# A change to a kernel

A Trainium2 kernel in raw Bass. Each change is traced through the code before it is run; then its result is given, and at the end why.

## The inputs

From the reference program:

~~~python
D_MODEL = 1024
BATCH = 1
SEQ = 512
DEPTH = 2
N_MIXERS = 2
RMS_EPS = 1e-6
ROPE_THETA = 10000.0
Q_BLOCK = 128
MAX_POS_OFFSET = 4096
DA_HEADS = 8
DA_QK_DIM = 64
DA_V_DIM = 2 * DA_QK_DIM
DA_WIDTH = DA_HEADS * DA_V_DIM
MLA_HEADS = 8
MLA_Q_LORA = 384
MLA_KV_LORA = 256
MLA_NOPE = 128
MLA_ROPE = 64
MLA_V = 128
MLA_WIDTH = MLA_HEADS * MLA_V
MLA_IN = MLA_Q_LORA + MLA_KV_LORA + MLA_ROPE + MLA_WIDTH
DEPTH_2 = 1
D_MIX = D_MODEL
HEAD_DIM = 64
D_ATTN = D_MIX // 2
N_HEADS = D_ATTN // HEAD_DIM
D_CONV = D_MIX - D_ATTN
D_IN = 3 * D_ATTN + 2 * D_CONV
CONV_WIDTH = 31
DILATED_BRANCHES = ((128, 1), (512, 4), (2048, 16))
ATTN_BLOCK = 128
N_GROUPS = 4
EXPERTS_PER_GROUP = 8
N_EXPERTS = N_GROUPS * EXPERTS_PER_GROUP
TOP_K_INNER = 2
D_EXPERT = D_MODEL // 2
MOE_BLOCK = 256
NORM_EPS = 1e-6
N_MOD = 6
_drawn_inputs = setup_inputs
def setup_inputs(seed=0):
    out = dict(first_inputs(seed))
    for name, value in second_inputs(seed + 1).items():
        if name != "x":
            out[name + "_2"] = value
    return out
def setup_inputs(seed=0):
    import zlib
    import numpy as np
    out = dict(_drawn_inputs(seed))
    spreads = {}
    factors = {'norm_g0': 4.371,
     'lam_q1': 4.156,
     'lam_k1': 5.876,
     'lam_q2': 8.0,
     'lam_k2': 8.0,
     'subln_g': 5.071,
     'ada_b1': 3.972,
     'norm_g1': 7.307,
     'q_a_norm_g': 8.0,
     'kv_a_norm_g': 6.588,
     'b_mod_2': 4.143,
     'g_norm1_2': 8.0,
     'conv_b_2': 8.0,
     'conv_ln_g_2': 8.0,
     'conv_ln_b_2': 8.0,
     'g_norm2_2': 4.768,
     'b_router_group_2': 5.712,
     'b_router_expert_2': 8.0}
    for name, (base, spread) in spreads.items():
        noise = np.random.default_rng([zlib.crc32(name.encode()), seed]).standard_normal(out[name].shape)
        drawn = base * np.exp(spread * noise) if base else spread * noise
        out[name] = __import__('jax').numpy.asarray(drawn.astype(out[name].dtype))
    for name, factor in factors.items():
        out[name] = (out[name] * factor).astype(out[name].dtype)
    return out
~~~

## The kernel

This version passes the check below. Parts that the changes do not touch are left out, as marked.

~~~python
import math
from contextlib import ExitStack
import numpy as np
import concourse.bass as bass
from concourse import mybir
F32 = mybir.dt.float32
I32 = mybir.dt.int32
ALU = mybir.AluOpType
ACT = mybir.ActivationFunctionType
AX = mybir.AxisListType
P = 128
T = 512
TT = T // P
D = 1024
KT = D // P
W = 512
# ... lines 17 to 21 left out
Q_LORA, KV_LORA, NOPE, ROPE, MLA_V = 384, 256, 128, 64, 128
MLA_SCALE = (NOPE + ROPE) ** -0.5
ALIBI_DIM = 64
# ... lines 25 to 28 left out
EXPERTS = GROUPS * PER_GROUP
FF = 512
FT = FF // P
WIDE, NARROW = 64, 32
FIXED, BIG, MIDDLE = 3, 7, 7
SMALL = EXPERTS - FIXED - BIG - MIDDLE
ROWS_OF = [WIDE] * FIXED + [2 * WIDE] * BIG + [WIDE] * MIDDLE + [NARROW] * SMALL
FIRST_ROW = [sum(ROWS_OF[:r]) for r in range(EXPERTS)]
# ... lines 37 to 39 left out
PAIRS_OUT_AT = 3
GATED = ((0, slice(0, T // 2)), (1, slice(0, T // 2)), (0, slice(T // 2, T)), (1, slice(T // 2, T)), (2, slice(0, T)), (3, slice(0, T)))
OVER = 16
# ... lines 43 to 48 stand in the diff
SLOT = 4
WIDE_ROWS = sum(ROWS_OF[:EXPERTS - SMALL])
N_WIDE = WIDE_ROWS // WIDE
# ... lines 52 to 60 left out
K_IDENT, K_UPPER, K_ONES, K_INV = 0, 128, 256, 384
K_IOTA4, K_IOTA32, K_SLOTS = 385, 389, 421
# ... lines 63 to 66 left out
K_COLS = K_TOKEN + TT
# ... lines 68 to 92 left out
class Steps:
    def __init__(self, eng, sem):
        self.eng, self.sem, self.n = eng, sem, 0
# ... lines 96 to 99 left out
    def settle(self, n=None):
        n = self.n if n is None else n
        if n > 0:
            self.eng.wait_ge(self.sem, n)
# ... lines 104 to 120 left out
def fused_kernel(nc, a, out, xs, ys, table):
    with ExitStack() as ctx:
        def sb(name, shape, dt=F32):
            return ctx.enter_context(nc.sbuf_tensor(name, shape, dt))
        def sem(name):
            return ctx.enter_context(nc.semaphore(name))
# ... lines 127 to 139 left out
        k_sb = sb("k_sb", [P, K_COLS])
# ... lines 141 to 143 left out
        norm_row = sb("norm_row", [P, D])
        mix = sb("mix", [P, 3, W])
        probsT = sb("probsT", [P, 2, W])
# ... lines 147 to 155 left out
        aff = [sb(f"aff{i}", [P, 8]) for i in range(4)]
# ... lines 157 to 167 left out
        score_banks = ctx.enter_context(nc.psum_tensor("score_banks", [P, 4, W], F32))
        psum = [score_banks[:, i, :] for i in range(4)]
        psum += [ctx.enter_context(nc.psum_tensor(f"bank{i}", [P, W], F32)) for i in range(4, 8)]
        ident = k_sb[:, K_IDENT:K_IDENT + P]
# ... lines 172 to 178 left out
        C_tok, D_tok = tok(bufC), tok(bufD)
# ... lines 180 to 186 left out
        NE = EXPERTS
        logits, by_e = route_buf(TT, GROUPS + NE), [route_buf(TT, NE) for _ in range(4)]
        masked, hit, cand, mask_v = by_e
# ... lines 190 to 194 left out
        best_at, place = route_buf(2 * TT), route_buf(2 * TT)
        SHARED = 4 * NE + 1
        shared, table_rows = route_buf(SHARED), route_buf(SHARED)
        item_cmp = route_buf(OVER, NE)
        over_f = route_buf(OVER + 2)
# ... lines 200 to 206 stand in the diff
            buf, lo = (bufD, 2048) if n < 10 else (bufB, 3072) if n < 20 else (bufD, 0)
            return buf[:, lo + n % 2 * W:lo + (n % 2 + 1) * W]
        def summed(n):
            return n if n > 0 else 1
        def c_loads():
            return [(silu_c[:, 8 * n:8 * n + 8], a[name][0].rearrange("(p k) -> p k", p=P)) for n, name in enumerate(("c", "c_2"))]
        def first_loads():
            return [(k_sb[:, :], a["constants"]), (bufE[:, 0:T].bitcast(I32), a["positions"].to_broadcast([P, T]))]
        def table_loads():
            loads = []
            rows = lambda name: (a[name][0] if len(a[name].shape) == 2 else a[name]).rearrange("(r c) -> r c", c=P)
# ... lines 218 to 246 left out
        act_filled, act_freed = sem("act_bank_filled"), sem("act_bank_freed")
        tr_filled, tr_freed = sem("transposed_bank_filled"), sem("transposed_bank_freed")
        dve_filled, dve_freed = sem("dve_bank_filled"), sem("dve_bank_freed")
        act_step, dve_step, pool_step = sem("act_step"), sem("dve_step"), sem("pool_step")
# ... lines 251 to 254 left out
        xn_ready, x_ready = sem("xn_ready"), sem("x_ready")
# ... lines 256 to 273 left out
        rows_zeroed = sem("row_buffers_zeroed")
# ... lines 275 to 281 left out
        onehot_ready, order_ready = sem("onehot_ready"), sem("expert_order_ready")
        xs_out, slots_out = sem("normed_rows_stored"), sem("slots_scattered")
        first_slots_in, slots_in = sem("first_slots_loaded"), sem("slots_loaded")
        over_slots_in = [sem(f"further_slots_loaded{m}") for m in range(2)]
        select_ready, summed_up, sum_taken = sem("selection_ready"), sem("results_summed"), sem("results_taken")
# ... lines 287 to 293 stand in the diff
        by_bank = lambda name: [sem(f"{name}_{j}") for j in "ab"]
        gu_done, down_done = by_bank("gate_up_done"), by_bank("down_done")
        hT_done, hT_copied = by_bank("h_transposed"), by_bank("h_transposed_copied")
        sg_ready, h_ready, y_ready = by_bank("silu_gate_ready"), by_bank("h_ready"), by_bank("y_ready")
        out_done = sem("out_stored")
        xg_scaled = sem("rows_scaled")
# ... lines 300 to 339 left out
        e_gu = [slots[:, p * 3 * 4096:(p * 3 + 2) * 4096].rearrange("p (m k n) -> p m k n", m=2, k=KT) for p in range(2)]
# ... lines 341 to 343 left out
        xg = [bufD[:, q * D:(q + 1) * D] for q in range(2)]
# ... lines 345 to 347 left out
        BANK_K = 4
        def xgT(q, rows):
            return (mix[:, 0, 0:KT * rows] if q == 0 else norm_row[:, 0:KT * rows]).rearrange("p (k s) -> p k s", k=KT)
# ... lines 351 to 357 left out
        tokens_256 = k_sb[:, K_UPPER:K_UPPER + 256]
        select = [[probsT[:, 1, 0:256], probsT[:, 1, 256:W]], [sinT[:, 256:T], flat(w_scaled)[:, 0:256]]]
        gates = {WIDE: cosT[:, :], NARROW: sinT[:, 0:256]}
        late_gate = probs[:, 3, :]
# ... lines 362 to 375 left out
        class Plan:
# ... lines 377 to 379 left out
            def add(self, rank):
                n, rows = len(self.items), ROWS_OF[rank]
                p, size, late = n % 3, min(rows, WIDE), n - (EXPERTS - LATE_ITEMS)
# ... lines 383 to 386 left out
                for lo in range(0, rows, size):
                    self.bank = 1 - self.bank
                    if late < 0:
                        buffers = range(3) if size == WIDE else range(3, 5)
                        buffer = min(buffers, key=lambda m: self.stores[m])
                        pieces.append(Piece(self.bank, lo, size, self.used[self.bank], buffer, self.stores[buffer]))
                        self.stores[buffer] += 1
                    else:
                        pieces.append(Piece(self.bank, lo, size, self.used[self.bank], 1 + late, self.stores[1 + late],
# ... lines 396 to 402 stand in the diff
                self.items.append(Item(n, p, n % 2, rank, rows, row_ids, pieces, self.loads[p], self.row_loads[n % 2],
                                       free_bank, free_after))
        plan = Plan()
        for rank in range(FIXED):
            plan.add(rank)
        for i in range(BIG):
            for rank in (FIXED + i, FIXED + BIG + MIDDLE + 2 * i, FIXED + BIG + i, FIXED + BIG + MIDDLE + 2 * i + 1):
                plan.add(rank)
        plan.add(EXPERTS - 1)
        items = plan.items
        late_pieces = [it.pieces[0] for it in items[-LATE_ITEMS:]]
        LATE_ROWS = NARROW * LATE_ITEMS
        assert sorted(it.rank for it in items) == list(range(EXPERTS))
# ... lines 416 to 427 left out
        SUMS = 2 * TT
# ... lines 429 to 444 left out
        def _(sp):
            n, halves = 0, 0
            for what, unit in order:
                if what == "outputs":
                    sp.wait_ge(og_ready, TT)
                    continue
                if what == "unit":
                    assert stream[n] == unit
                    if n >= RING:
                        sp.wait_ge(unit_used, n - RING + 1)
                    for dst, src in unit_parts(n):
                        sp.dma_start(dst, src).then_inc(w_in[n % RING], 16)
# ... lines 457 to 459 left out
                for half in range(2):
                    if halves >= 2:
                        sp.wait_ge(mod_used, halves - 1)
                    sp.dma_start(mod_half[halves % 2], src[:, 4 * half:4 * half + 4, :]).then_inc(mod_in[halves % 2], 16)
# ... lines 464 to 470 stand in the diff
            def load_ahead(p, j):
                w = (wg_d, wu_d, wd_d)[j]
                dst = e_gu[p][:, j] if j < 2 else e_down[p]
                sp.dma_start(dst, w[p].rearrange(("(p k) n -> p k n", "(k p) n -> p k n")[j == 2], p=P)).then_inc(e_in[p][j], 16)
            n_dense = len(stream)
            assert [n % RING for n in range(n_dense - RING, n_dense)] == [2, 0, 1]
            sp.wait_ge(unit_used, n_dense - 2)
            load_ahead(0, 2)
            sp.wait_ge(mod_used, halves)
            load_ahead(1, 0)
            sp.wait_ge(og_ready, 3 * TT)
# ... lines 482 to 484 left out
            sp.wait_ge(unit_used, n_dense - 1)
            load_ahead(0, 0)
            sp.wait_ge(unit_used, n_dense)
            load_ahead(0, 1)
            sp.wait_ge(xn_ready, 4 * TT)
# ... lines 490 to 496 stand in the diff
            for it in items[FIXED:]:
                load_expert(it, sp.value_load(order_ids[0:1, it.rank:it.rank + 1], min_val=0, max_val=EXPERTS - 1))
            sp.wait_ge(over_ready, 1)
            n_pairs = sp.value_load(over_ids[0:1, OVER + 1:OVER + 2], min_val=0, max_val=OVER // 2)
            sp.wait_ge(results_added, TT)
            with sp.If(n_pairs > 0), sp.Fori(0, n_pairs) as j:
                for it in further_items(j):
                    load_expert(it, sp.value_load(over_ids[0:1, bass.ds(it.rank, 1)], min_val=0, max_val=EXPERTS - 1))
            for tt in range(TT):
                sp.wait_ge(prod_ready, tt + 1)
                sp.dma_start(out[0][tt * P:(tt + 1) * P, :], bufA[:, tt * D:(tt + 1) * D]).then_inc(out_done, 16)
            sp.wait_ge(out_done, 16 * TT)
        @block.tensor
        def _(pe):
# ... lines 511 to 514 left out
            mm = nc.tensor.matmul
# ... lines 516 to 522 left out
            def every_8th(row, k):
                return row.rearrange("p (q k) -> p k q", k=KT)[:, k, :]
            def reduce_every_8th(half):
# ... lines 526 to 528 left out
                for k in range(KT):
                    last = mm(bank[64 * half:64 * half + 64, k:k + 1], every_8th(mod_acc(n), k), ones[:, 0:1], start=True, stop=True)
                last.then_inc(dve_filled, 1)
                reduced[0] += 1
            def reduce_columns():
# ... lines 534 to 536 left out
                for j in range(4):
                    last = mm(bank[:, j:j + 1], mod_acc(n)[:, j * P:(j + 1) * P], ones[:, 0:1], start=True, stop=True)
                last.then_inc(dve_filled, 1)
                reduced[0] += 1
            def reduce_row():
# ... lines 542 to 544 left out
                mm(bank[:, :], ones, mod_acc(n), start=True, stop=True).then_inc(dve_filled, 1)
                reduced[0] += 1
            def transposes(banks, filled, pieces):
                bank = banks.claim(pe)
                for i, piece in enumerate(pieces):
                    last = nc.tensor.transpose(bank[:, i * P:(i + 1) * P], piece, ident)
                last.then_inc(filled, 1)
            def norm_tile(n, t, cols=lambda row, k: row[:, k * P:(k + 1) * P]):
                pe.wait_ge(xn_ready, TT * n + t + 1)
# ... lines 554 to 557 left out
            def features(w, lo, kts, src, banks, filled, cols=slice(0, T)):
                bank = banks.claim(pe)
                for k in range(kts):
                    last = mm(bank[:, cols], w[:, k, lo:lo + P], src[:, k, cols],
                              start=(k == 0), stop=(k == kts - 1))
                last.then_inc(filled, 1)
            def tokens(rhs, cols, kts, src, t, banks, filled):
                bank = banks.claim(pe)
                for k in range(kts):
                    last = mm(bank[:, 0:cols], src[:, k, t * P:(t + 1) * P], rhs(k), start=(k == 0), stop=(k == kts - 1))
                last.then_inc(filled, 1)
# ... lines 569 to 587 left out
            def attention(base, score, width, weights, ready, pv, splits, out, begin, beside):
# ... lines 589 to 594 left out
                def flip(i):
                    pe.wait_ge(ready, base[1] + i + 1)
                    transposes(tr_banks, tr_filled, [weights(i)[:, j * P:(j + 1) * P] for j in range(width(i // HEADS) // P)])
                    freed_at.append(tr_banks.n)
                def output(i):
                    pe.wait_ge(tr_freed, freed_at[i])
                    bank = pv_banks.claim(pe)
                    pv(bank, i // HEADS, i % HEADS, probsT[:, i % 2, :]).then_inc(pv_filled, 1)
# ... lines 603 to 615 left out
            def attention_pairs(rows_ready, base, scores_of, width, output_of, out, between=None, begun=False):
# ... lines 617 to 620 left out
                def flip(i):
                    for c in range(2):
                        pe.wait_ge(rows_ready, base + 2 * i + c + 1)
                        rows = probs[:, 2 * (i % 2) + c, :]
                        transposes(tr_banks, tr_filled, [rows[:, j * P:(j + 1) * P] for j in range(width(i // 4) // P)])
                    freed_at.append(tr_banks.n)
# ... lines 627 to 649 left out
            def row_unit():
# ... lines 651 to 653 left out
                for k in range(KT):
                    last = mm(bank[0:1, :], silu_c[:, k:k + 1], unit_view(1)[:, k, :], start=(k == 0), stop=(k == KT - 1))
                last.then_inc(tr_filled, 1)
                pe.wait_ge(row_copied, 1)
                bank = dve_banks.claim(pe)
                for j in range(4):
                    last = mm(bank[:, j:j + 1], mod_acc(1)[0:1, j * P:(j + 1) * P], ones[0:1, 0:1], start=True, stop=True)
                last.then_inc(dve_filled, 1)
# ... lines 662 to 725 left out
            def pv_heads(bank, t, h, pT):
                for j in range(TT):
                    last = mm(bank[:, 0:P], pT[:, j * P:(j + 1) * P], C_tok[:, j, h * P:(h + 1) * P],
# ... lines 729 to 788 left out
            def scores1(banks, t, pair):
                for c, bank in enumerate(banks):
                    mm(bank[:, :], hT[:, 2 * pair + c, t * P:(t + 1) * P], A8[:, 2 * pair + c, :], start=True, stop=False)
                for c, bank in enumerate(banks):
                    r = slice(ROPE * c, ROPE * c + ROPE)
                    mm(bank[:, :], E5[r, pair, t * P:(t + 1) * P], E5[r, 4, :], start=False, stop=True).then_inc(act_filled, 1)
            def output1(bank, t, pair, pTs):
                for c, pT in enumerate(pTs):
                    h = 2 * pair + c
                    for j in range(TT):
                        last = mm(bank[:, c * P:(c + 1) * P], pT[:, j * P:(j + 1) * P], C_tok[:, j, h * P:(h + 1) * P],
# ... lines 800 to 821 left out
            mm(bank[:, 0:R], ones, w_shift[:, :], start=True, stop=True).then_inc(dve_filled, 1)
# ... lines 823 to 829 left out
            def scores2(banks, t, pair):
                n = P * (t + 1)
                for c, bank in enumerate(banks):
                    r = slice(ALIBI_DIM * c, ALIBI_DIM * (c + 1))
                    mm(bank[:, 0:n], A8[r, pair, t * P:(t + 1) * P], A8[r, 4 + pair, 0:n], start=True, stop=True).then_inc(act_filled, 1)
# ... lines 835 to 851 left out
            def output2(bank, t, pair, pTs):
                for j in range(t + 1):
                    for c, pT in enumerate(pTs):
                        lo = (2 * pair + c) * ALIBI_DIM
                        last = mm(bank[c * ALIBI_DIM:(c + 1) * ALIBI_DIM, 0:P], v2[:, j, lo:lo + ALIBI_DIM], pT[:, j * P:(j + 1) * P],
# ... lines 857 to 865 left out
            for lo, hi in ((0, TT - 1), (TT - 1, TT)):
# ... lines 867 to 869 left out
                for k in range(KT):
                    last = mm(bank[0:R, cols], w_scaled[:, k, :], hT[:, k, cols], start=(k == 0), stop=(k == KT - 1))
                last.then_inc(act_filled, 1)
            bank = dve_banks.claim(pe)
            for t in range(TT):
                pe.wait_ge(logitsT_ready, 1 if t < TT - 1 else 2)
                last = nc.tensor.transpose(bank[:, t * R:(t + 1) * R], logitsT[:, t * P:(t + 1) * P], ident[0:R, 0:R])
            last.then_inc(dve_filled, 1)
# ... lines 878 to 880 left out
            flat = lambda rows: rows.rearrange("p t e -> p (t e)")
            mm(bank[:, 0:n], upper, flat(mask_v), start=True, stop=False)
            pe.wait_ge(mask_ready, 2)
# ... lines 884 to 895 stand in the diff
                pe.wait_ge(xg_in[it.q], 16 * it.row_loads)
                pe.wait_ge(xgT_ready, it.n)
                pe.sem_inc(pe_passed, 1)
                for k in range(KT):
                    col = k % BANK_K * it.rows
# ... lines 901 to 921 stand in the diff
                    for c in range(pc.tiles):
# ... lines 923 to 928 stand in the diff
                for f in range(FT):
                    lo = f % per_tile * P + f // per_tile * pc.size
                    for c in range(pc.tiles):
                        last = mm(psum[6 + pc.bank][c * pc.size:(c + 1) * pc.size, 0:pc.cols], hTe[pc.bank][:, lo:lo + pc.size],
                                  e_down[it.p][:, f, c * pc.cols:(c + 1) * pc.cols], start=(f == 0), stop=(f == FT - 1))
                return last
            def sum_up(pieces, j, bank, done):
                t, half = j % SUMS // 2, j % 2
                r = slice(half * WIDE, (half + 1) * WIDE)
                for pc in pieces:
                    last = mm(bank[:, :], pc.select[t // 2][r, t % 2 * P:(t % 2 + 1) * P], y_buf[pc.buffer][r, :],
                              start=pc is pieces[0], stop=pc is pieces[-1])
                last.then_inc(done, 1)
# ... lines 942 to 948 left out
                    if j - banks_of_sums(j) >= first:
                        pe.wait_ge(sum_taken, j - banks_of_sums(j) + 1)
                    sum_up([pc], j, bank_of_sum(j), summed_up)
# ... lines 952 to 964 stand in the diff
                    pe.wait_ge(h_ready[pc.bank], pc.used + 1)
                    if not unrolled or pc.used:
                        pe.wait_ge(hT_copied[pc.bank], pc.used)
                    for j in range(FT // pc.tiles):
                        last = nc.tensor.transpose(psum[4 + pc.bank][:, j * P:(j + 1) * P], h_act[pc.bank][:, j * P:(j + 1) * P], ident)
                    last.then_inc(hT_done[pc.bank], 1)
                pe.wait_ge(e_in[it.p][2], 16 * it.loads)
                for pc in it.pieces:
                    pe.wait_ge(hT_copied[pc.bank], pc.used + 1)
# ... lines 974 to 982 stand in the diff
            with pe.If(n_pairs > 0):
                flip_rows(further_items(0)[0])
                with pe.Fori(0, n_pairs) as j:
                    pair = further_items(j)
                    item(pair[0], pair[1], unrolled=False)
                    item(pair[1], further_items(j + 1)[0], unrolled=False)
# ... lines 989 to 1001 left out
        def _(act):
# ... lines 1003 to 1013 left out
            def gate_bias(row, name, lo):
                src = a[name] if len(a[name].shape) == 2 else a[name].unsqueeze(0)
                act.dma_start(row[:, :], src[:, lo:lo + D].to_broadcast([P, D])).then_inc(bias_in, 16)
# ... lines 1017 to 1019 left out
            def raw_and_swapped(bank, raw, swapped, scale=1.0):
                fn(raw, bank[:, :], ACT.Copy, scale=scale).then_inc(raw_ready, 1)
# ... lines 1022 to 1026 left out
            def square(t, need_x, col):
                act.wait_ge(x_ready, need_x)
                fn(C_tok[:, t, :], x[:, t, :], ACT.Square, accum_out=ss[:, col:col + 1]).then_inc(squares_ready, 1)
# ... lines 1030 to 1039 left out
            def attention_pairs(base, width, scale, out, between=None, v_tile=None):
                n_steps = TT * HEADS // 2
                def exps(i):
                    act.wait_ge(max_ready, base + i + 1)
                    w = width(i // 4)
                    for c in range(2):
                        bank = act_banks.take(act)
                        j = 2 * i + c
                        fn(probs[:, 2 * (i % 2) + c, 0:w], bank[:, 0:w], ACT.Exp, bias=negmax[:, j:j + 1],
                           scale=scale, accum_out=sums[:, j:j + 1]).then_inc(act_freed, 1)
                        act.wait_ge(act_freed, act_banks.n)
# ... lines 1051 to 1072 left out
            def attention(base, width, splits, scale, stage, out, beside):
                n_steps = TT * HEADS
                def exps(i):
                    act.wait_ge(max_ready, base + i + 1)
                    for c in range(splits):
# ... lines 1078 to 1082 left out
                        ins.then_inc(act_freed, 1)
                    act.wait_ge(act_freed, act_banks.n)
                    act.sem_inc(exp_ready, 1)
                def copy_T(i):
                    bank = tr_banks.take(act)
                    w = width(i // HEADS)
                    fn(probsT[:, i % 2, 0:w], bank[:, 0:w], ACT.Copy).then_inc(tr_freed, 1)
# ... lines 1090 to 1107 left out
            def table_column(dst, n):
                bank = act_banks.take(act)
                fn(dst[:, :], bank[:, 0:n], ACT.Copy).then_inc(act_freed, 1)
# ... lines 1111 to 1113 left out
            for t in range(TT):
                fn(C_tok[:, t, :], x[:, t, :], ACT.Square, accum_out=ss[:, t:t + 1]).then_inc(squares_ready, 1)
# ... lines 1116 to 1120 left out
            for k in range(KT):
                bank = act_banks.take(act)
                fn(hT[:, k, :], bank[:, :], ACT.Copy).then_inc(act_freed, 1)
            act.wait_ge(act_freed, act_banks.n)
# ... lines 1125 to 1136 left out
            for f in range(16):
                if f == 4:
# ... lines 1139 to 1142 left out
                    act.sem_inc(act_freed, 1)
# ... lines 1144 to 1147 left out
                act.sem_inc(act_freed, 1)
# ... lines 1149 to 1244 left out
            for n, (j, cols) in enumerate(GATED):
# ... lines 1246 to 1248 left out
                fn(mix[:, n % 2, cols], bank[:, cols], ACT.Sigmoid).then_inc(act_freed, 1)
                act.wait_ge(act_freed, act_banks.n)
# ... lines 1251 to 1253 left out
            for u in range(2):
                for j in range(4):
                    bank = act_banks.take(act)
                    fn(A8[:, 4 * u + j, :], bank[:, :], ACT.Copy, scale=0.125 if u == 0 else 1.0).then_inc(act_freed, 1)
            act.wait_ge(act_freed, act_banks.n)
# ... lines 1259 to 1290 left out
            act.dma_start(gate_row[:, :], a["g_final_2"].unsqueeze(0).to_broadcast([P, D])).then_inc(norm_row_in, 16)
            for cols in (slice(0, T - P), slice(T - P, T)):
                bank = act_banks.take(act)
                fn(logitsT[:, cols], bank[0:R, cols], ACT.Copy).then_inc(act_freed, 1)
                act.wait_ge(act_freed, act_banks.n)
# ... lines 1296 to 1300 left out
            def item(it, unrolled=True):
                for pc in it.pieces:
                    act.wait_ge(gu_done[pc.bank], pc.used + 1)
                    if not unrolled or pc.used:
                        act.wait_ge(h_ready[pc.bank], pc.used)
                    fn(sg[pc.bank][:, 0:pc.ff], psum[2 + pc.bank][:, 0:pc.ff], ACT.Silu).then_inc(sg_ready[pc.bank], 1)
                for pc in it.pieces:
                    act.wait_ge(hT_done[pc.bank], pc.used + 1)
                    if not unrolled or pc.used:
                        act.wait_ge(down_done[pc.bank], pc.used)
                    fn(hTe[pc.bank][:, 0:pc.ff], psum[4 + pc.bank][:, 0:pc.ff], ACT.Copy).then_inc(hT_copied[pc.bank], 1)
                if unrolled and it.n < EXPERTS - LATE_ITEMS:
                    for pc in it.pieces:
                        act.wait_ge(y_ready[pc.bank], pc.used + 1)
                        row = FIRST_ROW[it.rank] + pc.lo
                        for c in range(pc.tiles):
                            act.dma_start(ys[row:row + pc.size, c * pc.cols:(c + 1) * pc.cols],
                                          y_buf[pc.buffer][c * pc.size:(c + 1) * pc.size, 0:pc.cols]).then_inc(y_out[pc.buffer], 16)
# ... lines 1319 to 1322 left out
            act.dma_start(big_slots, big_rows.rearrange("(n s) w -> s n w", s=2 * WIDE)).then_inc(slots_in, 16)
# ... lines 1324 to 1327 left out
            for c in range(1, P // NARROW):
                act.dma_start(narrow_slots[c * NARROW:(c + 1) * NARROW, SMALL - LATE_ITEMS:, :],
                              table[MAIN - LATE_ROWS:MAIN, :].rearrange("(n s) w -> s n w", s=NARROW)).then_inc(slots_in, 16)
# ... lines 1331 to 1341 left out
        def _(pool):
# ... lines 1343 to 1381 left out
            gp.dma_start(blocks, norm_row[0:ZERO_P, :].unsqueeze(1).to_broadcast([ZERO_P, blocks.shape[1], D])).then_inc(zeros_out, 16)
# ... lines 1383 to 1390 left out
            gp.memset(bufD[:, 0:1792], 0.0).then_inc(rows_zeroed, 1)
# ... lines 1392 to 1396 left out
                                          own_slot[:, k * TT + t, :], None).then_inc(slots_out, 16)
            gp.memset(bufD[:, 1792:2048], 0.0).then_inc(rows_zeroed, 1)
            pool.wait_ge(rows_zeroed, 2)
# ... lines 1400 to 1407 stand in the diff
                gp.indirect_dma_start(xg[it.q][0:it.rows], None, xs[:, :],
                                      bass.IndirectOffsetOnAxis(ap=it.row_ids[0:it.rows, 0:1].bitcast(I32), axis=0),
                                      bounds_check=T - 1, oob_is_err=False).then_inc(xg_in[it.q], 16)
            def load_over(j, m, selected=None):
# ... lines 1412 to 1415 left out
                for c in range(2):
                    gp.dma_start(over_slots[c * WIDE:(c + 1) * WIDE, m, :], table[bass.ds(first_of_table(j, m), WIDE), :])\
                        .then_inc(over_slots_in[m], 16)
# ... lines 1419 to 1425 stand in the diff
                pool.wait_ge(y_out[n], 16 * (P // (NARROW if n > 2 else WIDE)) * plan.stores[n])
            pool.sem_inc(pool_passed, 1)
# ... lines 1428 to 1442 left out
        def _(dve):
# ... lines 1444 to 1447 left out
            def chain(ins):
                steps(ins)
                steps.settle()
# ... lines 1451 to 1454 left out
            def first_of(values, best, n, iota, hits, cands, hot, idx):
                bb = lambda c: c.unsqueeze(2).to_broadcast([P, TT, n])
                ib = iota.unsqueeze(1).to_broadcast([P, TT, n])
                chain(v.tensor_tensor(hits, values, bb(best), ALU.is_lt))
                chain(v.scalar_tensor_tensor(out=cands, in0=hits, scalar=float(BEYOND), in1=ib, op0=ALU.mult, op1=ALU.add))
                chain(v.tensor_reduce(idx, cands, AX.X, ALU.min))
                chain(v.tensor_tensor(hot, ib, bb(idx), ALU.is_equal))
# ... lines 1462 to 1472 stand in the diff
                dve.wait_ge(dve_freed, dve_banks.n)
                chain(v.tensor_tensor(logits, logits, b_router[:, :].unsqueeze(1).to_broadcast([P, TT, R]), ALU.add))
                g_log, e_log = logits[:, :, 0:GROUPS], logits[:, :, GROUPS:]
# ... lines 1476 to 1491 left out
                v.tensor_tensor(rt_gexp, g_log, g_max.unsqueeze(2).to_broadcast([P, TT, GROUPS]), ALU.subtract).then_inc(gexp_in, 1)
# ... lines 1493 to 1503 left out
                chain(v.reciprocal(w1, w1))
                chain(v.tensor_tensor(own_weight[:, 0, :], w1, pg, ALU.mult))
                chain(v.tensor_tensor(own_weight[:, 1, :], own_weight[:, 0, :], rt_d, ALU.mult))
# ... lines 1507 to 1512 stand in the diff
                                             op0=ALU.mult, op1=ALU.add))
                chain(v.scalar_tensor_tensor(out=e_key, in0=count, scalar=float(NE), in1=k_sb[0:NE, K_TIE + NE:K_TIE + NE + 1],
                                             op0=ALU.mult, op1=ALU.add))
                chain(v.tensor_scalar(keys[0:NE, :], keys[0:NE, :], e_key, None, ALU.is_gt))
                chain(v.tensor_reduce(e_rank, keys[0:NE, :], AX.X, ALU.add))
                chain(v.tensor_scalar(ranked[0:NE, :], iota32[0:NE, :], float(BEYOND), e_rank, ALU.add, ALU.is_equal))
# ... lines 1519 to 1533 left out
                before = table_rows[:, 3 * NE:SHARED]
                by_tile = lambda row: row.unsqueeze(1).to_broadcast([P, TT, NE])
                steps(v.tensor_tensor(cand, ranks, by_tile(first_row), ALU.add))
                steps(v.scalar_tensor_tensor(out=offset, in0=before[:, 0:NE], scalar=float(WIDE), in1=offset, op0=ALU.mult, op1=ALU.add))
                chain(v.tensor_tensor(hit, ranks, by_tile(own_rows), ALU.is_ge))
                chain(v.tensor_tensor(hit, hit, by_tile(offset), ALU.mult))
                chain(v.tensor_tensor(cand, cand, hit, ALU.add))
                chain(v.tensor_tensor(picked.rearrange("p (k t) e -> p k t e", k=2), hots.rearrange("p (k t) e -> p k t e", k=2),
                                      cand.unsqueeze(1).to_broadcast([P, 2, TT, NE]), ALU.mult))
# ... lines 1543 to 1563 stand in the diff
            def scale_x(n):
                wait_rstd()
                for t in range(TT):
                    v.tensor_scalar(C_tok[:, t, :], x[:, t, :], ss[:, t:t + 1], None, ALU.mult).then_inc(xn_ready, 1)
            def scale_tile(t, col):
                wait_rstd()
                v.tensor_scalar(C_tok[:, t, :], x[:, t, :], ss[:, col:col + 1], None, ALU.mult).then_inc(xn_ready, 1)
# ... lines 1571 to 1626 left out
            def rope(dst):
                raw, swapped = rope_pair(ropes[0])
# ... lines 1629 to 1635 left out
            def residual_part(u, t):
                bank = dve_banks.take(dve)
                j = (4 * u + t) % 2
                v.tensor_tensor(mix[:, j, :], bank[:, :], gate_row[:, u * W:(u + 1) * W], ALU.mult).then_inc(dve_freed, 1)
# ... lines 1640 to 1679 left out
            dve.wait_ge(act_freed, 1)
# ... lines 1681 to 1820 left out
            for nb in range(2):
                for t in range(TT):
                    bank = dve_banks.take(dve)
                    v.tensor_copy(C_tok[:, t, nb * W:(nb + 1) * W], bank[:, :]).then_inc(dve_freed, 1)
# ... lines 1825 to 1930 left out
            def scale2(i):
# ... lines 1932 to 1934 left out
                for c in range(2):
                    rows = probs[:, 2 * (i % 2) + c, 0:n]
                    v.tensor_scalar(rows, rows, inv_sums[:, 2 * i + c:2 * i + c + 1], None, ALU.mult).then_inc(scaled_ready, 1)
            def post2(i):
# ... lines 1939 to 1941 left out
                if p == 3:
                    dve.wait_ge(dve_freed, dve_banks.n)
                    dve.sem_inc(og_ready, 1)
# ... lines 1945 to 1963 stand in the diff
                        dve.wait_ge(hT_done[pc.bank], pc.used)
                    dve.wait_ge(sg_ready[pc.bank], pc.used + 1)
                    v.tensor_tensor(h_act[pc.bank][:, 0:pc.ff], sg[pc.bank][:, 0:pc.ff], psum[2 + pc.bank][:, pc.ff:2 * pc.ff],
                                    ALU.mult).then_inc(h_ready[pc.bank], 1)
            def gated_results(it, unrolled=True):
                for pc in it.pieces:
                    dve.wait_ge(down_done[pc.bank], pc.used + 1)
# ... lines 1971 to 1977 left out
                    v.tensor_tensor(y_buf[pc.buffer].rearrange("p (c n) -> p c n", c=times),
                                    psum[6 + pc.bank][:, 0:pc.cols].unsqueeze(1).to_broadcast([P, times, pc.cols]),
                                    late_gate.rearrange("p (c n) -> p c n", c=times), ALU.mult).then_inc(y_ready[pc.bank], 1)
# ... lines 1981 to 1993 left out
                dve.sem_inc(results_added, 1)
            for size, gate in gates.items():
                cols = D * size // P
# ... lines 1997 to 2018 stand in the diff
                        selection(pc, select_ready)
            for j in range(SUMS):
                add_sum(j, bank_of_sum(j), summed_up, sum_taken, j)
# ... lines 2022 to 2024 left out
            swiglu(items[-1])
# ... lines 2026 to 2029 left out
            with dve.If(n_pairs > 0):
                flip(further_items(0)[0], items[-1])
                for n in range(2):
                    dve.wait_ge(y_out[n], 16 * (P // WIDE) * plan.stores[n])
# ... lines 2034 to 2058 left out
def constants():
    k = np.zeros((P, K_COLS), np.float32)
    k[:, K_IDENT:K_IDENT + P] = np.eye(P)
    half = ROPE // 2
# ... lines 2063 to 2069 left out
    first, rows = np.array(FIRST_ROW), np.array(ROWS_OF)
# ... lines 2071 to 2111 left out
~~~

## The check

Each version is built for the chip and then run in the instruction-level simulator with its race detector on. The run must end, and the outputs must be finite and agree with the reference within bounds. A version can fail by a data race, a semaphore race, a deadlock, NaN or inf, wrong values, a read of memory that it has not written, or a refusal by the build. The simulator fills memory that was never written with NaN and refuses most reads of bytes that still belong to an earlier tile.

## Change 1, to the kernel above

~~~diff
--- before.py
+++ after.py
@@ -43,6 +43,8 @@
 ALL_ROWS = MAIN + (OVER + 2) * WIDE
 FILL_P, ZERO_P = 96, 64
 LATE_ITEMS = 2
+PICKED = 2
+BELOW = -1024.0
 Z_FIRST = 2
 Z_STEPS = ((0, 1, 8), (1, 16, 24), (16, 29, 16))
 Z_SILU_AT = 15
@@ -200,7 +202,8 @@
         keys, ranked = route_buf(NE), route_buf(NE)
         chosen = item_cmp[0:NE, 0:3, :]
         per_e = route_buf(8)
-        onehot, onehot_2 = (probsT[:, 1, n * TT * WIDE:(n + 1) * TT * WIDE].rearrange("p (t s) -> p t s", t=TT) for n in range(2))
+        onehot = probsT[:, 1, :].rearrange("p (t s) -> p t s", t=TT)
+        slots_below = probsT[:, 0, 0:WIDE]
         R = GROUPS + NE
         logitsT = mix[0:R, 2, :]
         def mod_acc(n):
@@ -287,7 +290,7 @@
         over_select_ready, over_summed_up, over_sum_taken = sem("over_selection"), sem("over_summed"), sem("over_taken")
         over_ready = sem("further_items_ready")
         e_in = [[sem(f"expert_{n}_loaded{p}") for n in ("gate", "up", "down")] for p in range(3)]
-        rows_picked, picked_copied = sem("first_rows_picked"), sem("first_rows_copied")
+        rows_picked, gate_read = sem("first_rows_picked"), sem("first_gates_read")
         xg_in = [sem(f"rows_loaded{p}") for p in range(2)]
         xg_read = sem("rows_transposed")
         xgT_ready = sem("rowsT_ready")
@@ -396,7 +399,7 @@
                                             row_ids, select[late]))
                     self.used[self.bank] += 1
                 self.loads[p] += 1
-                self.row_loads[n % 2] += n > 0
+                self.row_loads[n % 2] += n >= PICKED
                 before = self.last_piece[p]
                 free_bank, free_after = (before.bank, before.used + 1) if before is not None else (0, 0)
                 self.last_piece[p] = pieces[-1]
@@ -464,7 +467,10 @@
                     halves += 1
             def load_expert(it, e):
                 for j, w in enumerate((wg_d, wu_d, wd_d)):
-                    sp.wait_ge((gu_done, gu_done, down_done)[j][it.free_bank], it.free_after)
+                    if j == 0 and it.n < 2 * FIXED:
+                        sp.wait_ge(gate_read, it.n - FIXED + 1)
+                    else:
+                        sp.wait_ge((gu_done, gu_done, down_done)[j][it.free_bank], it.free_after)
                     src = w[bass.ds(e, 1), :, :].rearrange(("o (p k) n -> p (o k) n", "o (k p) n -> p (o k) n")[j == 2], p=P)
                     dst = e_gu[it.p][:, j] if j < 2 else e_down[it.p]
                     sp.dma_start(dst, src).then_inc(e_in[it.p][j], 16)
@@ -490,7 +496,7 @@
             sp.dma_start(xs.rearrange("(t p) d -> p t d", p=P), C_tok).then_inc(xs_out, 16)
             sp.wait_ge(logitsT_ready, 2)
             load_ahead(2, 1)
-            sp.wait_ge(rows_picked, 1)
+            sp.wait_ge(rows_picked, 2)
             sp.wait_ge(xs_out, 16)
             load_ahead(2, 2)
             sp.wait_ge(order_ready, 1)
@@ -884,12 +890,25 @@
             mm(bank[:, 0:n], ones, flat(above[:, 0:TT, :]), start=False, stop=True)
             mm(bank[0:EXPERTS, n:n + EXPERTS], ones[:, 0:EXPERTS], above[:, TT, :], start=True, stop=True)
             mm(bank[0:EXPERTS, n + EXPERTS:n + EXPERTS + 1], above[:, TT, :], ones[:, 0:1], start=True, stop=True).then_inc(dve_filled, 1)
+            def pick_rows(*ks):
+                for k in ks:
+                    col = k % BANK_K * PICKED * WIDE
+                    for t in range(TT):
+                        last = mm(psum[k // BANK_K][:, col:col + PICKED * WIDE], every_8th(C_tok[:, t, :], k), onehot[:, t, :],
+                                  start=(t == 0), stop=(t == TT - 1))
+                return last
+            pe.wait_ge(act_freed, act_banks.n)
+            pe.wait_ge(xn_ready, 4 * TT)
+            pe.wait_ge(onehot_ready, 1)
+            pick_rows(0, 1)
             pe.wait_ge(ranked_ready, 1)
             bank = dve_banks.claim(pe)
             mm(bank[0:1, SHARED:SHARED + EXPERTS], k_sb[0:EXPERTS, K_EXPERT:K_EXPERT + 1], ranked[0:EXPERTS, :], start=True, stop=True)
+            pick_rows(2, 3).then_inc(rows_picked, 1)
             pe.wait_ge(shared_ready, 1)
             mm(bank[:, 0:SHARED], ones[0:EXPERTS, :], shared[0:EXPERTS, :], start=True, stop=True).then_inc(dve_filled, 1)
-            pe.wait_ge(act_freed, act_banks.n)
+            last = pick_rows(4, 5, 6, 7)
+            last.then_inc(rows_picked, 1)
             pe.wait_ge(tr_freed, tr_banks.n)
             pe.wait_ge(dve_freed, dve_banks.n)
             def flip_rows(it):
@@ -901,21 +920,6 @@
                     last = nc.tensor.transpose(psum[k // BANK_K][:, col:col + it.rows], every_8th(xg[it.q][0:it.rows], k),
                                                ident[0:it.rows, 0:it.rows])
                 last.then_inc(xg_read, 1)
-            def pick_rows():
-                pe.wait_ge(xn_ready, 4 * TT)
-                pe.wait_ge(onehot_ready, 1)
-                for t in range(TT):
-                    for c in range(2):
-                        last = mm(psum[4][c * WIDE:(c + 1) * WIDE, :], onehot[:, t, :], C_tok[:, t, c * W:(c + 1) * W],
-                                  start=(t == 0), stop=(t == TT - 1))
-                last.then_inc(rows_picked, 1)
-                pe.wait_ge(picked_copied, 1)
-                for k in range(KT):
-                    col = k % BANK_K * WIDE
-                    for c in range(2):
-                        r = slice(c * WIDE, (c + 1) * WIDE)
-                        last = mm(psum[k // BANK_K][r, col:col + WIDE], every_8th(xg[0][r, 0:W], k), ident[r, r], start=True, stop=True)
-                last.then_inc(xg_read, 1)
             def gate_up(it, pc):
                 rows = xgT(it.q, it.rows)[:, :, pc.lo:pc.lo + pc.size]
                 for k in range(KT):
@@ -923,6 +927,17 @@
                         out = psum[2 + pc.bank][c * pc.size:(c + 1) * pc.size, 0:2 * pc.ff].rearrange("p (m n) -> p m n", m=2)
                         last = mm(out, rows[:, k, :], e_gu[it.p][:, :, k, c * pc.ff:(c + 1) * pc.ff],
                                   start=(k == 0), stop=(k == KT - 1))
+                return last
+            def gate_then_up(it, pc):
+                rows = xgT(it.q, it.rows)
+                for m in range(2):
+                    pe.wait_ge(e_in[it.p][m], 16 * it.loads)
+                    for k in range(KT):
+                        for c in range(pc.tiles):
+                            last = mm(psum[2 + pc.bank][c * pc.size:(c + 1) * pc.size, m * pc.ff:(m + 1) * pc.ff], rows[:, k, :],
+                                      e_gu[it.p][:, m, k, c * pc.ff:(c + 1) * pc.ff], start=(k == 0), stop=(k == KT - 1))
+                    if m == 0:
+                        last.then_inc(gate_read, 1)
                 return last
             def down(it, pc):
                 per_tile = FT // pc.tiles
@@ -952,13 +967,14 @@
             def item(it, ahead=None, unrolled=True):
                 if it is items[-1]:
                     sums(0)
-                pe.wait_ge(e_in[it.p][0], 16 * it.loads)
-                pe.wait_ge(e_in[it.p][1], 16 * it.loads)
                 pe.wait_ge(xgT_ready, it.n + 1)
+                if it.n >= FIXED:
+                    pe.wait_ge(e_in[it.p][0], 16 * it.loads)
+                    pe.wait_ge(e_in[it.p][1], 16 * it.loads)
                 for pc in it.pieces:
                     if not unrolled or pc.used:
                         pe.wait_ge(h_ready[pc.bank], pc.used)
-                    gate_up(it, pc).then_inc(gu_done[pc.bank], 1)
+                    (gate_up if it.n >= FIXED else gate_then_up)(it, pc).then_inc(gu_done[pc.bank], 1)
                 for pc in it.pieces:
                     if ahead is not None and pc is it.pieces[-1]:
                         flip_rows(ahead)
@@ -974,9 +990,8 @@
                     if not unrolled or pc.used:
                         pe.wait_ge(y_ready[pc.bank], pc.used)
                     down(it, pc).then_inc(down_done[pc.bank], 1)
-            pick_rows()
             for it, after in zip(items, items[1:]):
-                item(it, after)
+                item(it, after if after.n >= PICKED else None)
             item(items[-1])
             pe.wait_ge(over_ready, 1)
             n_pairs = pe.value_load(over_ids[0:1, OVER + 1:OVER + 2], min_val=0, max_val=OVER // 2)
@@ -1400,8 +1415,8 @@
             pool.wait_ge(xs_out, 16)
             pool.wait_ge(first_slots_in, 16)
             def load_rows(it, unrolled=True):
-                if not unrolled or it.n > 1:
-                    pool.wait_ge(xg_read, it.n - 1)
+                if not unrolled or it.n > PICKED + 1:
+                    pool.wait_ge(xg_read, it.n - PICKED - 1)
                     pool.sem_inc(pool_passed, 1)
                 if unrolled and it.n == FIXED:
                     pool.wait_ge(slots_in, 16 * N_SLOT_LOADS)
@@ -1419,7 +1434,7 @@
                 pool.wait_ge(over_slots_in[m], 32 * it.row_loads - 32 * plan.row_loads[m])
                 pool.sem_inc(pool_passed, 1)
                 load_rows(it, unrolled=False)
-            for it in items[1:]:
+            for it in items[PICKED:]:
                 load_rows(it)
             pool.wait_ge(zeros_out, 16)
             for n in range(5):
@@ -1462,11 +1477,12 @@
             def route():
                 iota4 = k_sb[:, K_IOTA4:K_IOTA4 + GROUPS]
                 iota32 = k_sb[:, K_IOTA32:K_IOTA32 + NE]
-                items = k_sb[:, K_SLOTS:K_SLOTS + OVER]
+                over_items = k_sb[:, K_SLOTS:K_SLOTS + OVER]
                 slot_ids = k_sb[:, K_SLOTS:K_SLOTS + WIDE]
                 g_idx, g_max, m1, m2, pg = by_t[1:6]
                 first_hot, second_hot = hots[:, 0:TT, :], hots[:, TT:, :]
                 steps(v.memset(above[:, 0, :], 0.0))
+                steps(v.tensor_scalar(slots_below, slot_ids, BELOW, None, ALU.add))
                 bank = dve_banks.take(dve)
                 raw = bank[:, 0:TT * R].rearrange("p (t n) -> p t n", t=TT)
                 v.tensor_tensor(logits, raw, ss[:, 0:TT].unsqueeze(2).to_broadcast([P, TT, R]), ALU.mult).then_inc(dve_freed, 1)
@@ -1507,6 +1523,12 @@
                 bank = dve_banks.take(dve)
                 n = TT * NE
                 ranks = bank[:, 0:n].rearrange("p (t e) -> p t e", t=TT)
+                rank_below = best_at.rearrange("p (t e) -> p t e", t=TT)
+                chain(v.scalar_tensor_tensor(out=rank_below, in0=mask_v[:, :, 0:PICKED], scalar=BELOW, in1=ranks[:, :, 0:PICKED],
+                                             op0=ALU.mult, op1=ALU.add))
+                v.tensor_tensor(onehot.rearrange("p t (e s) -> p t e s", e=PICKED),
+                                slots_below.unsqueeze(1).unsqueeze(1).to_broadcast([P, TT, PICKED, WIDE]),
+                                rank_below.unsqueeze(3).to_broadcast([P, TT, PICKED, WIDE]), ALU.is_equal).then_inc(onehot_ready, 1)
                 counts, count = bank[0:NE, n:n + NE], bank[0:NE, n + NE:n + NE + 1]
                 e_key, e_rank, e_rows, e_more = per_e[0:NE, 0:1], per_e[0:NE, 1:2], per_e[0:NE, 2:5], per_e[0:NE, 5:6]
                 steps(v.scalar_tensor_tensor(out=keys[0:NE, :], in0=counts, scalar=float(NE), in1=k_sb[0:NE, K_TIE:K_TIE + NE],
@@ -1543,21 +1565,16 @@
                 chain(v.tensor_reduce(place, picked, AX.X, ALU.add))
                 chain(v.tensor_copy(dest[:, :, :].rearrange("p k t -> p (k t)"), place))
                 dve.sem_inc(dest_ready, 1)
-                for k, hot in enumerate((onehot, onehot_2)):
-                    steps(v.tensor_tensor(hot, slot_ids.unsqueeze(1).to_broadcast([P, TT, WIDE]),
-                                          place[:, k * TT:(k + 1) * TT].unsqueeze(2).to_broadcast([P, TT, WIDE]), ALU.is_equal))
-                steps.settle()
-                chain(v.tensor_tensor(onehot, onehot, onehot_2, ALU.add))
-                dve.sem_inc(onehot_ready, 1)
                 chain(v.tensor_copy(order_ids[0:1, :], bank[0:1, SHARED:SHARED + NE]))
                 dve.sem_inc(order_ready, 1)
                 dve.sem_inc(dve_freed, 2)
+                flip(items[0])
                 chain(v.tensor_tensor(item_cmp, before[:, 1:NE + 1].unsqueeze(1).to_broadcast([P, OVER, NE]),
-                                      items.unsqueeze(2).to_broadcast([P, OVER, NE]), ALU.is_le))
+                                      over_items.unsqueeze(2).to_broadcast([P, OVER, NE]), ALU.is_le))
                 chain(v.tensor_reduce(over_f[:, 0:OVER], item_cmp, AX.X, ALU.add))
                 chain(v.tensor_scalar(over_f[:, 0:OVER], over_f[:, 0:OVER], float(NE - 1), None, ALU.min))
                 half = item_cmp[:, 0, 0:OVER]
-                chain(v.tensor_scalar(half, items, 2.0, before[:, NE:NE + 1], ALU.mult, ALU.is_lt))
+                chain(v.tensor_scalar(half, over_items, 2.0, before[:, NE:NE + 1], ALU.mult, ALU.is_lt))
                 chain(v.tensor_reduce(over_f[:, OVER + 1:OVER + 2], half, AX.X, ALU.add))
                 chain(v.tensor_copy(over_ids[:, :], over_f))
                 dve.sem_inc(over_ready, 1)
@@ -1945,19 +1962,24 @@
                     dve.sem_inc(oT_ready, 1)
             attention(TT * HEADS // 2, maxima2, scale2, post2, begun=2)
             residual_and_norm()
-            route()
             def flip(it, ahead_of=None):
-                dve.wait_ge(xg_read, it.n + 1)
+                if it.n >= PICKED:
+                    dve.wait_ge(xg_read, it.n - PICKED + 1)
                 if ahead_of is not None:
                     pc = ahead_of.pieces[-1]
                     dve.wait_ge(gu_done[pc.bank], pc.used + 1)
                 rows = xgT(it.q, it.rows)
                 for b in range(2):
                     ks = slice(b * BANK_K, (b + 1) * BANK_K)
-                    v.tensor_tensor(rows[:, ks, :], psum[b][:, 0:BANK_K * it.rows].rearrange("p (k s) -> p k s", k=BANK_K),
-                                    aff[3][:, ks].unsqueeze(2).to_broadcast([P, BANK_K, it.rows]), ALU.mult).then_inc(xg_scaled, 1)
+                    raw = psum[b][:, 0:BANK_K * it.rows].rearrange("p (k s) -> p k s", k=BANK_K)
+                    if it.n < PICKED:
+                        dve.wait_ge(rows_picked, b + 1)
+                        raw = psum[b].rearrange("p (k n s) -> p k n s", k=BANK_K, n=PICKED)[:, :, it.n, :]
+                    v.tensor_tensor(rows[:, ks, :], raw, aff[3][:, ks].unsqueeze(2).to_broadcast([P, BANK_K, it.rows]), ALU.mult)\
+                        .then_inc(xg_scaled, 1)
                 dve.wait_ge(xg_scaled, 2 * it.n + 2)
                 v.tensor_tensor(rows, rows, mods[3][:, 0:8].unsqueeze(2).to_broadcast([P, KT, it.rows]), ALU.add).then_inc(xgT_ready, 1)
+            route()
             def swiglu(it, unrolled=True):
                 for pc in it.pieces:
                     if not unrolled or pc.used:
@@ -1997,22 +2019,23 @@
                 for c in range(P // size):
                     rows = slice(c * size, (c + 1) * size)
                     steps(v.tensor_copy(gate[rows, :], norm_row[rows, c * cols:(c + 1) * cols]))
-            dve.wait_ge(rows_zeroed, 1)
-            dve.wait_ge(rows_picked, 1)
-            v.tensor_copy(xg[0][:, 0:W], psum[4][:, :]).then_inc(picked_copied, 1)
-            flip(items[0])
-            for i in range(4):
-                steps(v.tensor_scalar(tokens_256[:, i * WIDE:(i + 1) * WIDE], k_sb[:, K_SLOTS:K_SLOTS + WIDE], float(i * WIDE), None, ALU.add))
-            steps.settle()
-            chain(v.memset(late_gate, 0.0))
-            for c in range(P // NARROW):
-                rows, half = slice(c * NARROW, (c + 1) * NARROW), slice(c % 2 * 256, c % 2 * 256 + 256)
-                steps(v.tensor_copy(late_gate[rows, half], gates[NARROW][rows, :]))
-            steps.settle()
+            flip(items[1])
+            def prepare_late_items():
+                for i in range(4):
+                    steps(v.tensor_scalar(tokens_256[:, i * WIDE:(i + 1) * WIDE], k_sb[:, K_SLOTS:K_SLOTS + WIDE], float(i * WIDE), None, ALU.add))
+                steps.settle()
+                chain(v.memset(late_gate, 0.0))
+                for c in range(P // NARROW):
+                    rows, half = slice(c * NARROW, (c + 1) * NARROW), slice(c % 2 * 256, c % 2 * 256 + 256)
+                    steps(v.tensor_copy(late_gate[rows, half], gates[NARROW][rows, :]))
+                steps.settle()
             for it, after in zip(items[:-1], items[1:]):
                 swiglu(it)
-                flip(after, it)
+                if after.n >= PICKED:
+                    flip(after, it)
                 gated_results(it)
+                if it.n == 0:
+                    prepare_late_items()
                 if it.n == FIXED:
                     dve.wait_ge(slots_in, 16 * N_SLOT_LOADS)
                     for pc in late_pieces:
~~~

### Trace

1. Hunks in order.
 - Constants `PICKED = 2` and `BELOW = -1024.0` are added.
 - `onehot` becomes all of `probsT[:, 1, :]` as [P, 4, 128], and `slots_below` is `probsT[:, 0, 0:64]`.
 - `gate_read` replaces `picked_copied`.
 - `row_loads` counts items with n >= 2.
 - SP: `load_expert` waits on `gate_read` for the gate of items 3 to 5, and `load_ahead(2, 2)` waits for `rows_picked` 2.
 - PE: `pick_rows(*ks)` writes psum[0] and psum[1] in three portions. The old `pick_rows` goes, `gate_then_up` is added, and the waits of `item` and its `ahead` argument change.
 - Pool: thresholds on `xg_read` shift by two, and gathers start at items[2].
 - DVE: `route` builds the one-hot from ranks in `best_at`, and a local is renamed `over_items`. `flip` moves above `route()`; items 0 and 1 are flipped from picked rows. Late preparation moves behind item 0.

2. One-hot values. `rank_below` is mask * (-1024) + rank, and `slots_below` is slot - 1024. With mask 1 they are equal exactly when rank = slot. With mask 0 a rank of at least 0 never equals a number in [-1024, -961]. A rank of 64 or more matches no slot, as the further items need. All numbers are small integers, exact in fp32. Columns 0 and 1 of the mask are experts 0 and 1; items[0] and items[1] have ranks 0 and 1, and `load_ahead` loads `w[p]` for those ranks. Values agree.

3. Operands of the new DVE instructions. The `scalar_tensor_tensor` has one PSUM input (`ranks`) and one SBUF input, and the Trainium skill's PSUM page allows one tensor input from PSUM. The `is_equal` has partition plus three free dims, [P, 4, 2, 64], the rank that `picked` already uses with [P, 2, 4, 32]. `slots_below` is written through `steps`, and every following `chain` settles the whole count before the read. `rank_below` is written by a `chain`. Whether a left-out line still needs `best_at` after that point is not printed; `place`, the later result, is another buffer.

4. Could `slots_below` overwrite weights that PE still reads? `route()` starts after `residual_and_norm()`, whose banks PE fills after the attention outputs that read `probsT`. PE works in order, so those reads are complete.

5. Picking on PE. For k = 0, col = 0; for k = 3, col = 384; for k = 4, psum[1] and col = 0; for k = 7, 384 to 512. Each bank is filled exactly. Each k runs t = 0..3 to its end before the next k begins, so a `start` in the same bank clears bits of finished groups only and leaves their data. Output partition q holds feature 8q + k, the layout of `every_8th(xg...)`. The first writes come after `act_freed`, `xn_ready` 16 and `onehot_ready` 1. The `tr_freed` and `dve_freed` waits come later; the assignment of those banks is left out, while the four `score_banks` are psum[0..3]. No printed line places a DVE bank on psum[0] or psum[1].

6. Deadlock in `route`? PE fills ranks, waits `onehot_ready`, picks 0 and 1, waits `ranked_ready`, picks 2 and 3 (`rows_picked` 1), waits `shared_ready`, fills the shared bank, picks 4 to 7 (`rows_picked` 2). DVE emits one-hot, ranked, shared, then `dve_freed` +2, and only then `flip(items[0])`, which waits for 1 and 2. PE's `dve_freed` wait is therefore fed before DVE waits. SP's wait for 2 depends on nothing behind SP. No cycle closes.

7. `flip` for the first trips. Item 0 reads columns (k, 0, s) of psum[0] after `rows_picked` 1 and of psum[1] after 2, then waits `xg_scaled` 2. Item 1 reads (k, 1, s) and waits `xg_scaled` 4. PE writes psum[1] while DVE reads psum[0]: different banks. PE's first `flip_rows` is for item 2, called within item 1, and waits `xgT_ready` >= 2, so both flips have finished reading before psum[0] is overwritten.

8. `xg_read` counts. Item 2's transposes make it 1, and `flip` waits 2 - 2 + 1 = 1. Pool's item 4 reuses `xg[0]` after `xg_read` >= 4 - 3 = 1. Item 31 waits 28, which item 29 makes. `row_loads` is 1 for items 2 and 3 and 15 for items 30 and 31, matching 15 gathers per buffer. The removed `rows_zeroed` wait protected a DVE copy into `xg[0]` that is gone; Pool still waits for 2. `pool_passed` and `pe_passed` receive fewer unrolled increments, and no printed line waits on either.

9. `norm_row` and gates. The gate copies read `norm_row`, then `flip(items[1])` writes `norm_row[:, 0:512]` with no settle between. The reader stands first on the same FIFO engine, which drains each instruction before the next starts. The gate copies' own settle has moved into `prepare_late_items`, after `gated_results(items[0])` reads `cosT`. Is that read ordered? Between them stand two flip writes whose completion DVE awaits by `xg_scaled` 4, a further wait for `down_done`, and other DVE instructions. The skill's VectorE page says one intervening DVE op or a semaphore removes the stale read. This closes on in-order completion.

10. `gate_then_up`. Items 0 to 2 have one 64-row piece, tiles 2, ff 256. Gate goes to columns 0:256 and up to 256:512 on partitions 0:64 and 64:128. The up group's `start` clears bits after the gate group ended; gate data stay. The two tiles are in different quadrants. `gate_read` reaches 1, 2, 3; items 3, 4, 5 wait 1, 2, 3 and overwrite slots p = 0, 1, 2. The up and down loads keep their `gu_done` and `down_done` waits. Each matmul half waits its own `e_in`.

11. Weights over C_tok: `load_ahead(2, 2)` now waits for the final pick, so no read of `C_tok` is outstanding. The late preparation overwrites `upper` and `ones` after item 0's results, later than all route reads and before the late items use it.

12. Further items. `load_expert`, `flip` and `item` now test `it.n` in plain Python with no `unrolled` guard, while inside `Fori` the item number seems to depend on `j`. If `n` compares as a number of at least 32, every test takes the ordinary branch, and the counts shifted in step 8 stay consistent. `further_items` is left out, and how a loop value compares is not printed either. This stays an open risk of a refusal, not a shown fault.

13. Weighing. Counts, banks, values and buffer reuse agree throughout the printed lines. The riskiest new access is `flip(items[1])` over `norm_row` together with the unsettled gate copies, closed by DVE order and `dve.wait_ge(xg_scaled, 2 * it.n + 2)`. The unguarded tests of `it.n` are the main way to be wrong, as a build refusal. The forecast is a pass.

Verdict before the run: it passes the check (chance of passing: 63 in 100).

### Result

The version failed with a data race.

~~~text
RaceCondition: Single-core race (core 0)
WRITE(norm_row) without proper synchronization with prior op READ(norm_row) which is DVE instruction #1016, but this WRITE is only synchronized with DVE instructions through #1015.
Prior Instruction I-10920 : DVE TensorCopy out=[dt.float32@cosT_set:[[512, 64], [1, 512]]] in=[dt.float32@norm_row_set:[[1024, 64], [1, 512]]]  update:S[dve_step]++1
Current Instruction I-10927 : DVE TensorTensor wait:S[first_rows_picked]>=1 out=[dt.float32@norm_row_set:[[1024, 128], [1, 256]]] in=[dt.float32@score_banks_set+64:[[2048, 128], [128, 4], [1, 64]], dt.float32@aff3_set:[[8, 128], [1, 4], [0, 64]]] op=AluOpType.mult  update:S[rows_scaled]++1
~~~

## Trying a fix

Step 9 saw this pair but wrongly cleared it by DVE order. The message's reader, I-10920, is a WIDE gate copy into `cosT` from 64 partitions of `norm_row`, DVE instruction #1016. The writer, I-10927, is the first multiply of `flip(items[1])`, whose `xgT(1, 64)` is `norm_row[:, 0:512]`; its first half is 256 columns. Its wait for `first_rows_picked` says nothing of the copies, so synchronization reaches only #1015. The `xg_scaled` wait comes after this write. Moving the settle into `prepare_late_items`, and placing `flip(items[1])` before it, set the race off. The copies already increment `dve_step`, so a `steps.settle()` after the loop, before the flip, orders every copy's read. It also settles the gates for `gated_results`. `flip(items[0])` follows `route`'s settled chains and needs none.

~~~diff
--- before.py
+++ after.py
@@ -2020,4 +2020,5 @@
                     rows = slice(c * size, (c + 1) * size)
                     steps(v.tensor_copy(gate[rows, :], norm_row[rows, c * cols:(c + 1) * cols]))
+            steps.settle()
             flip(items[1])
             def prepare_late_items():
~~~

The wait counts all gate copies, WIDE and NARROW, before either half of `norm_row` is overwritten. They depend on nothing behind `flip(items[1])`, so the wait cannot close a cycle, and it changes no count and takes no space. The remaining risk is a later fault hidden by the early stop: the further items' tests of `it.n` or the shifted waits. The build accepted those tests, and the printed counts agree, so a pass is likely. Chance of passing: 82 in 100.

The patched version passed the check.

The pass confirms that `steps.settle()` before `flip(items[1])` closes the reported race and that no further fault shows in the simulator; the patched version was not run on a chip. It closes the race with a real wait on `dve_step`; whether a chip needed that wait is not shown. Step 12's feared refusal does not occur; whether the further items ran is not shown. The printed lines show no other place to mend.

## Why change 1 failed

The deciding rule, from the message: for this race detector a DVE write needs a wait or an explicit drain that covers an earlier DVE read of the same bytes; queue order does not count. Formerly the two `steps.settle()` calls and the chained memset after `flip(items[0])`, which wrote `mix`, protected these copies. Likely only the checker objects: the Trainium skill's PSUM page calls VectorE's queue strict FIFO, and every copy overlapping the written columns has another copy before the flip.

The trace in hindsight. Step 9 reached the exact pair and closed it wrongly: "The reader stands first on the same FIFO engine, which drains each instruction before the next starts." It took queue order as enough for the race detector and DRAIN for a completion fence. The VectorE page calls it "a start-to-start gap, **not** a data-visibility fence", though the stale reads that it measured are reads after writes, not a write after a read as here. The kernel itself pairs dependent DVE instructions with `chain` or `steps.settle()`.

Step 9's second question, the `cosT` read in `gated_results(items[0])`, was also closed on in-order completion, but there a real DVE wait, on `xg_scaled` 4, stands between the copies and the read. The new settle covers it as well. Step 13 repeats the wrong closure: the `xg_scaled` wait that it cites comes after the multiplies that write `norm_row`.

The counts in step 8 hold on recount.

To carry over. When a change moves a block that holds `steps.settle()`, list the unsettled `steps(...)` reads before it and check whether the next DVE write to those bytes still has a wait or an explicit drain that covers them; do not close that on DVE queue order under this race detector.
